# A change to a kernel

A Trainium2 kernel in raw Bass. Each change is traced through the code before it is run; then its result is given, and at the end why.

## The inputs

From the reference program:

~~~python
D_MODEL = 1024
BATCH = 1
SEQ = 1024
DEPTH = 2
DEC_BATCH = 8
DEC_SEQ = 1
PAST_LEN = 2048
PAGE_SIZE = 128
HEAD_DIM = 64
CONV_WIDTH = 256
CONV_K = 3
MLA_HEADS = 8
Q_RANK = 256
KV_RANK = 128
QK_NOPE = 64
QK_ROPE = 32
V_DIM = 64
ROPE_THETA = 10000.0
Q_BLOCK = 128
MLSTM_HEADS = 4
MLSTM_DH = 64
MLSTM_WIDTH = MLSTM_HEADS * MLSTM_DH
MLSTM_CHUNK = 64
MIX_WIDTH = CONV_WIDTH + MLA_HEADS * V_DIM + MLSTM_WIDTH
N_MIX_HEADS = MIX_WIDTH // HEAD_DIM
N_IN = 3 * CONV_WIDTH + Q_RANK + KV_RANK + QK_ROPE + 4 * MLSTM_WIDTH + 2 * MLSTM_HEADS
N_GROUPS = 4
EXPERTS_PER_GROUP = 8
N_EXPERTS = N_GROUPS * EXPERTS_PER_GROUP
TOP_K = 2
D_EXPERT = 256
MOE_BLOCK = 128
D_PLE = 256
DN_ALPHA = (2 * DEPTH) ** 0.25
DN_BETA = (8 * DEPTH) ** -0.25
LN_EPS = 1e-5
RMS_EPS = 1e-6
kernel_name = "hymba_conv_mla_mlstm_hmoe_step"
~~~

The reference program's inputs, by name, type and shape:

~~~text
x_prompt: float32 [1, 1024, 1024]
x_sample: float32 [8, 1, 1024]
cache_ckv: float32 [2, 160, 128, 128]
cache_krope: float32 [2, 160, 128, 32]
state_conv: float32 [2, 8, 2, 256]
state_mlstm_C: float32 [2, 8, 4, 64, 64]
state_mlstm_n: float32 [2, 8, 4, 64]
state_mlstm_m: float32 [2, 8, 4]
page_table: int32 [8, 16]
p_prompt: float32 [2, 1, 1024, 256]
p_sample: float32 [2, 8, 1, 256]
ln0_g: float32 [1024]
ln0_b: float32 [1024]
w_in: float32 [2, 1024, 2216]
conv_w: float32 [2, 3, 256]
q_norm_g: float32 [2, 256]
w_uq: float32 [2, 256, 768]
kv_norm_g: float32 [2, 128]
w_ukv: float32 [2, 128, 1024]
mlstm_gate_b: float32 [2, 8]
mix_norm_g: float32 [2, 1024]
w_out: float32 [2, 1024, 1024]
ln1_g: float32 [2, 1024]
ln1_b: float32 [2, 1024]
w_group: float32 [2, 1024, 4]
b_group: float32 [2, 4]
w_expert: float32 [2, 1024, 32]
b_expert: float32 [2, 32]
e_gate: float32 [2, 32, 1024, 256]
e_up: float32 [2, 32, 1024, 256]
e_down: float32 [2, 32, 256, 1024]
w_pe: float32 [2, 256, 1024]
w_pg: float32 [2, 1024, 1024]
ln2_g: float32 [2, 1024]
ln2_b: float32 [2, 1024]
~~~

## The kernel

This version passes the check below. Parts that the changes do not touch are left out, as marked.

~~~python
from contextlib import ExitStack, nullcontext
import concourse.bass as bass
from concourse import mybir
F32 = mybir.dt.float32
I32 = mybir.dt.int32
ALU = mybir.AluOpType
ACT = mybir.ActivationFunctionType
AX = mybir.AxisListType
ds = bass.ds
P = 128
D = 1024
KC = D // P
SEQ, DECB, PAST = 1024, 8, 2048
DEPTH = 2
TP = SEQ // P
# ... lines 16 to 19 left out
CONVW, QR, KVR, ROPE, NOPE, VD = 256, 256, 128, 32, 64, 64
H, QK = 8, 96
HALF = ROPE // 2
NH, DH, MW = 4, 64, 256
# ... lines 24 to 32 left out
SCALE = float(QK) ** -0.5
PAGES, PAGE = PAST // P, P
# ... lines 35 to 37 left out
def tile_turns(eng, tiles=NT):
# ... lines 39 to 43 left out
class Steps:
    def __init__(self, eng, sem, turn, steps):
        self.eng, self.sem, self.base, self.steps, self.n = eng, sem, turn * steps, steps, 0
    def did(self, ins):
        self.n += 1
        ins.then_inc(self.sem, 1)
    def wait(self):
        self.eng.wait_ge(self.sem, self.base + self.n)
    def end(self):
        assert self.n == self.steps, (self.n, self.steps)
class Phase:
    def __init__(self, nc):
        self.nc, self.sems = nc, []
# ... lines 57 to 60 left out
    def sb(self, name, shape, dt=F32):
        return self.ctx.enter_context(self.nc.sbuf_tensor(name, shape, dt))
    def ps(self, name, shape, dt=F32):
        return self.ctx.enter_context(self.nc.psum_tensor(name, shape, dt))
    def sem(self, name):
        s = self.ctx.enter_context(self.nc.semaphore(name))
        self.sems.append(s.num)
        return s
    def sem2(self, name):
        return [self.sem(f"{name}{i}") for i in range(2)]
# ... lines 71 to 80 left out
def rows(t, n=P):
    return ds(t * P, n)
def of_layer(ap, layer):
    inner = "abcd"[:len(ap.shape) - 1]
    return ap[ds(layer, 1)].rearrange(f"l {' '.join(inner)} -> (l {inner[0]}) {' '.join(inner[1:])}")
def row_of_layer(ap, layer):
    return ap[ds(layer, 1), :].broadcast_to([P, ap.shape[1]])
def layer_norm_steps(dve, st, x, stats, mv, rstd_in, hold):
    st.did(dve.bn_stats(stats[:, 0, :], x[:, 0:512]))
    st.did(dve.bn_stats(stats[:, 1, :], x[:, 512:1024]))
    st.wait()
    dve.memset(hold, 0.0)
    st.did(dve.bn_aggr(mv, stats[:, :, :]))
    st.wait()
# ... lines 95 to 101 stand in the diff
        self.ckv = ph.sb("pc_ckv", [P, DECB * PAGES, LX])
        self.kr = ph.sb("pc_kr", [P, DECB * PAGES, ROPE])
        self.table_loaded = ph.sem("table_loaded")
        self.pages_loaded = [ph.sem(f"pages_loaded{i}") for i in range(3)]
    def load(self, eng, d, layer, first, count, phase):
        n_phys = d["cache_ckv"].shape[1]
        with eng.Fori(0, count) as p:
            page = eng.value_load(self.table[0:1, ds(first + p, 1)], min_val=0, max_val=n_phys - 1)
            eng.dma_start(self.ckv[:, ds(first + p, 1), 0:KVR].rearrange("k o n -> k (o n)"),
                          d["cache_ckv"][ds(layer, 1), ds(page, 1)].rearrange("l g k n -> (l g k) n")).then_inc(self.pages_loaded[phase], 16)
            eng.dma_start(self.kr[:, ds(first + p, 1), :].rearrange("k o n -> k (o n)"),
                          d["cache_krope"][ds(layer, 1), ds(page, 1)].rearrange("l g k n -> (l g k) n")).then_inc(self.pages_loaded[phase], 16)
Z_CHUNKS = [(c, min(512, N_IN - c)) for c in range(0, N_IN, 512)]
NZ = len(Z_CHUNKS)
R_SLOTS = 3
def stream_and_project(nc, d, layer, ident):
# ... lines 118 to 121 left out
    with Phase(nc) as ph:
# ... lines 123 to 128 left out
        base = ph.sb(f"{name}_base", [P, R_SLOTS, D])
# ... lines 130 to 143 left out
        tp = [ph.ps(f"{name}_tp{i}", [P, 4, P]) for i in range(2)]
        zp = [ph.ps(f"{name}_zp{i}", [P, 512]) for i in range(NZ)]
        gains, z_stored = ph.sem("gains"), ph.sem2("z_stored")
        loaded, stored = ([ph.sem(f"{n}{i}") for i in range(R_SLOTS)] for n in ("loaded", "stored"))
# ... lines 148 to 150 left out
        tp_done, xT_ready, z_done, z_ready, z_ended = (ph.sem(n) for n in ("tp_done", "xT_ready", "z_done", "z_ready", "z_ended"))
        def projecting(eng):
            return nullcontext() if entry else eng.If(layer + 1 < LAYERS)
        with nc.Block() as block:
            @block.sync
            def _(sp):
                def load(t):
                    if t >= R_SLOTS:
                        sp.wait_ge(free, t - R_SLOTS + 1)
                    sp.dma_start(base[:, t % R_SLOTS, :], d["x_all" if entry else "BASE"][rows(t)]).then_inc(loaded[t % R_SLOTS], 16)
# ... lines 161 to 166 left out
                for t in range(NT):
                    if t + R_SLOTS < NT:
                        load(t + R_SLOTS)
                    with projecting(sp):
                        sp.wait_ge(z_ready, NZ * (t + 1))
                        sp.dma_start(d["Z"][ds(PAD + t * P, P)], z[:, t % 2, :]).then_inc(z_stored[t % 2], 16)
# ... lines 173 to 177 left out
            def _(pool):
                if entry:
# ... lines 180 to 184 left out
                    pool.dma_start(d["Y"][SEQ:ROWS], zero[:, 0:D]).then_inc(zero_stored, 16)
# ... lines 186 to 199 left out
            def _(pe):
                def transposes(t):
                    pe.wait_ge(o_ready, t + 1)
                    if t >= 1:
                        pe.wait_ge(xT_ready, 2 * t)
                    for c in range(KC):
                        last = pe.transpose(tp[c // 4][:, c % 4, :], o[:, t % R_SLOTS, c::KC], ident[:, :])
                        if c % 4 == 3:
                            last.then_inc(tp_done, 1)
# ... lines 209 to 225 left out
            def _(act):
# ... lines 227 to 234 left out
                def copy_transposes(t):
                    for n in range(2):
                        act.wait_ge(tp_done, 2 * t + n + 1)
# ... lines 238 to 263 left out
            def _(dve):
# ... lines 265 to 307 left out
def mla_prepare(nc, d, layer, ident, cache):
    with Phase(nc) as ph:
# ... lines 310 to 329 left out
        qT = ph.sb("mp_qT", [QK, 2, H, P])
        kT = ph.sb("mp_kT", [QK, 2, H, P])
        v = ph.sb("mp_v", [P, 2, H * VD])
        tp = ph.ps("mp_tp", [P, 4, P])
# ... lines 334 to 340 left out
        w_split, lat_ready, tp_done = ph.sem("w_split"), ph.sem("lat_ready"), ph.sem("tp_done")
# ... lines 342 to 345 left out
        with nc.Block() as block:
            @block.sync
            def _(sp):
# ... lines 349 to 361 left out
            def _(act):
                def squares_of(t):
                    act.wait_ge(ms_ready, t + 1)
                    act.activation(sq[:, 0:QR], of_tile(zq, t, 0, QR), ACT.Square, accum_out=ss[:, 0:1]).then_inc(squares, 1)
                    act.wait_ge(squares, 2 * t + 1)
                    act.activation(sq[:, 0:KVR], of_tile(zq, t, QR, QR + KVR), ACT.Square, accum_out=ss[:, 1:2]).then_inc(squares, 1)
                    act.wait_ge(ms_ready, t + 2)
                    act.activation(sd[:, :], ms[:, :], ACT.Sqrt).then_inc(sd_ready, 1)
                def queries_out(t, s, r):
                    act.wait_ge(q_stored[s], 16 * (r + 1))
                    for n in range(2):
                        act.wait_ge(qt_done, 2 * t + n + 1)
                        act.activation(qT[:, s, 4 * n:4 * n + 4, :], qtp[n][:, :, :], ACT.Copy).then_inc(qT_ready, 1)
                    act.wait_ge(qT_ready, 2 * t + 2)
                    act.dma_start(d["QT"][:, :, rows(t)].rearrange("h p n -> p h n"), qT[:, s]).then_inc(q_stored[s], 16)
                def turn(t, s, r, first, last_tile):
# ... lines 378 to 381 left out
                    for n in range(2):
                        act.wait_ge(q_done, 2 * t + n + 1)
                        act.activation(q[:, 4 * n:4 * n + 4, :], qp[n][:, :, :], ACT.Copy).then_inc(q_copied, 1)
                    act.wait_ge(kv_done, 2 * t + 2)
                    act.wait_ge(kv_stored[s], 16 * (3 * r + 1))
                    act.activation(v[:, s, :], vp[:, :], ACT.Copy).then_inc(v_ready, 1)
                    act.wait_ge(kT_ready, 3 * t + 4)
                    act.dma_start(d["KT"][:, :, rows(t)].rearrange("h p n -> p h n"), kT[:, s]).then_inc(kv_stored[s], 16)
                    act.wait_ge(v_ready, t + 2)
                    act.dma_start(d["V"][rows(t)], v[:, s, :]).then_inc(kv_stored[s], 16)
# ... lines 392 to 400 left out
                act.activation(wuk[:, :, :], wukv[:, :, 0:NOPE], ACT.Copy).then_inc(w_split, 1)
                act.activation(wuv[:, :, :], wukv[:, :, NOPE:], ACT.Copy).then_inc(w_split, 1)
# ... lines 403 to 410 left out
            def _(dve):
# ... lines 412 to 436 left out
                def turn(t, s, r, first, last_tile):
                    st = Steps(dve, r_steps, t, ROTATE_STEPS)
                    dve.wait_ge(tp_done, t + 1)
                    dve.tensor_copy(cT[:, s, :, :], tp[:, 0:3, :]).then_inc(cT_ready, 1)
# ... lines 441 to 445 left out
                    for n in range(2):
                        dve.wait_ge(kv_done, 2 * t + 1)
                        dve.tensor_copy(kT[0:NOPE, s, 4 * n:4 * n + 4, :], ktp[n][:, :, :]).then_inc(kT_ready, 1)
# ... lines 449 to 469 left out
                skewed_turns(dve, turn)
            @block.tensor
            def _(pe):
# ... lines 473 to 478 left out
                def turn(t, s, r, first, last_tile):
                    pe.wait_ge(lat_ready, t + 1)
                    for c in range(2):
                        pe.transpose(tp[:, c, :], cqn[:, c * P:(c + 1) * P], ident[:, :])
                    pe.transpose(tp[:, 2, :], ckvn[:, s, :], ident[:, :])
                    pe.transpose(tp[0:QK, 3, :], kpad[:, s, :], ident[:, :]).then_inc(tp_done, 1)
                    if not first:
                        queries(t - 1)
                    pe.wait_ge(cT_ready, t + 1)
                    for n in range(2):
                        for c in range(2):
                            last = pe.matmul(qp[n][:, :, :].rearrange("p h n -> p (h n)"), cT[:, s, c, :], wuq[:, c, 4 * QK * n:4 * QK * (n + 1)],
# ... lines 491 to 493 left out
                    for h in range(H):
                        last = pe.matmul(ktp[h // 4][:, h % 4, :], wuk[:, h, :], cT[:, s, 2, :], start=True, stop=True)
                    last.then_inc(kv_done, 1)
                    pe.wait_ge(v_ready, t + 1)
                    pe.matmul(vp[:, :], cT[:, s, 2, :], wuv[:, :, :].rearrange("p h n -> p (h n)"), start=True, stop=True).then_inc(kv_done, 1)
                pe.wait_ge(w_loaded, 32)
# ... lines 500 to 531 stand in the diff
        cb = ph.sb("cv_b", [P, CONVW])
        u = ph.sb("cv_u", [P, 3, CONVW])
        yc = ph.sb("cv_y", [P, CONVW])
        past = ph.sb("cv_past", [DECB, 2, CONVW])
        cv_w, cv_in, cv_out, cv_state = (d["sw"][n] for n in ("cv_w", "cv_in", "cv_out", "cv_state"))
        cv, paced = ph.sem("cv"), ph.sem("paced")
        with nc.Block() as block:
# ... lines 539 to 662 stand in the diff
                pool.dma_start(cwr[:, :, :].rearrange("p k n -> p (k n)"),
                               d["conv_w"].rearrange("l k n -> l (k n)")[ds(layer, 1), :].broadcast_to([P, 3 * CONVW])).then_inc(cv_w, 16)
                pool.wait_ge(cv_w, 16 * (layer + 1))
                pool.sem_inc(paced, 1)
                def gated(st, n):
                    for k in range(3):
                        st.did(pool.tensor_tensor(yc[0:n, :] if k == 0 else cch[0:n, k, 0:CONVW], u[0:n, k, :], cwr[0:n, k, :], ALU.mult))
                    for k in range(1, 3):
                        st.wait()
                        st.did(pool.tensor_tensor(yc[0:n, :], yc[0:n, :], cch[0:n, k, 0:CONVW], ALU.add))
# ... lines 673 to 675 left out
                with pool.Fori(0, TP) as t:
                    st = Steps(pool, cv, t, 9)
                    for k in range(3):
                        pool.dma_start(cch[:, k, :], d["Z"][ds(t * P + k, P), C_CC:C_CC + 2 * CONVW]).then_inc(cv_in, 16)
                    pool.dma_start(cb[:, :], d["Z"][ds(PAD + t * P, P), C_CB:C_CB + CONVW]).then_inc(cv_in, 16)
                    pool.wait_ge(cv_in, IN_ALL * layer + 64 * (t + 1))
                    for k in range(3):
                        st.did(pool.tensor_tensor(u[:, k, :], cch[:, k, 0:CONVW], cch[:, k, CONVW:], ALU.mult))
                    st.wait()
                    gated(st, P)
                    st.end()
                    pool.dma_start(d["Y"][rows(t), 0:CONVW], yc[:, :]).then_inc(cv_out, 16)
# ... lines 688 to 693 left out
                pool.dma_start(cch[0:DECB, 2, :], d["Z"][s0:s0 + DECB, C_CC:C_CC + 2 * CONVW]).then_inc(cv_in, 16)
                pool.dma_start(cb[0:DECB, :], d["Z"][s0:s0 + DECB, C_CB:C_CB + CONVW]).then_inc(cv_in, 16)
# ... lines 696 to 702 left out
                pool.dma_start(d["Y"][SEQ:SEQ + DECB, 0:CONVW], yc[0:DECB, :]).then_inc(cv_out, 16)
# ... lines 704 to 709 left out
def mlstm_prompt(nc, d, layer, ident, cache, sample):
    with Phase(nc) as ph:
# ... lines 712 to 733 left out
        qT = ph.sb("ml_qT", [DH, 2, NH, P])
        qsT = ph.sb("ml_qsT", [DH, 2, NH, P])
        kT = ph.sb("ml_kT", [DH, 2, NH, P])
# ... lines 737 to 748 left out
        pg = [ph.ps(f"ml_pg{i}", [P, 512]) for i in range(3)]
        pa = ph.ps("ml_pa", [P, NH, P])
        pqk = ph.ps("ml_pqk", [P, NH, P])
        pn = ph.ps("ml_pn", [P, NH, VX])
        pu = ph.ps("ml_pu", [DH, NH, VX])
        px = ph.ps("ml_px", [P, 512])
        loaded0, x_loaded, y_stored = ph.sem("loaded0"), ph.sem2("x_loaded"), ph.sem2("y_stored")
        g_tp, g_steps, g_act, g_cols = ph.sem("g_tp"), ph.sem("g_steps"), ph.sem("g_act"), ph.sem("g_cols")
        v_steps, x_free, scaled, tp_done = ph.sem("v_steps"), ph.sem("x_free"), ph.sem("scaled"), ph.sem("tp_done")
        qT_ready, kT_ready, a_done, e_ready = ph.sem("qT_ready"), ph.sem("kT_ready"), ph.sem("a_done"), ph.sem("e_ready")
        d_ready, s_ready, n_done, u_done = ph.sem("d_ready"), ph.sem("s_ready"), ph.sem("n_done"), ph.sem("u_done")
        st_ready, den_ready, y_ready, so_ready = ph.sem("st_ready"), ph.sem("den_ready"), ph.sem("y_ready"), ph.sem("so_ready")
        carry_ready, so_loaded, b_done = ph.sem("carry_ready"), ph.sem("so_loaded"), ph.sem("b_done")
        final, out_done = ph.sem("final"), ph.sem("out_done")
        def chunks(eng, turn):
            with eng.Fori(0, TP // 2 - 1) as r:
                for s in range(2):
                    turn(2 * r + s, s, r, False)
            for s in range(2):
                turn(TP - 2 + s, s, TP // 2 - 1, s == 1)
        with nc.Block() as block:
            @block.sync
            def _(sp):
# ... lines 772 to 774 left out
                sp.dma_start(maskT[:, :], d["c_causalT"]).then_inc(loaded0, 16)
                sp.dma_start(so[:, :, :, :].rearrange("p c h n -> p c (h n)"),
                             d["Z"][PAD:PAD + SEQ, C_MO:C_MO + MW].rearrange("(c p) n -> p c n", p=P)).then_inc(so_loaded, 16)
                sample.load(sp, d, layer)
                with sp.Fori(0, TP // 2) as r:
                    for s in range(2):
# ... lines 781 to 787 stand in the diff
                sp.dma_start(of_layer(d["m_p"], layer).rearrange("(h o) -> h o", o=1), m[:, SEQ - 1:SEQ]).then_inc(out_done, 16)
                sp.wait_ge(out_done, 48)
            @block.gpsimd
            def _(pool):
                sample.clear(pool)
            @block.tensor
            def _(pe):
# ... lines 795 to 810 left out
                def transposes(t, s, r):
                    pe.wait_ge(x_loaded[s], 16 * (r + 1))
                    pe.wait_ge(scaled, t + 1)
                    for h in range(NH):
                        last = pe.matmul(pa[:, h, :], headrow[:, h, :], a[:, ds(t * P, P)], start=True, stop=True)
                    last.then_inc(a_done, 1)
                    for h in range(NH):
                        pe.transpose(pg[0][0:DH, h * P:(h + 1) * P], x[:, s, h * DH:(h + 1) * DH], ident[:, :])
                    for h in range(NH):
                        pe.transpose(pg[1][0:DH, h * P:(h + 1) * P], qs[:, s, h, :], ident[:, :])
                    for h in range(NH):
                        last = pe.transpose(pg[2][0:DH, h * P:(h + 1) * P], ks[:, s, h, :], ident[:, :])
                    last.then_inc(tp_done, 1)
                def turn(t, s, r, last_chunk):
# ... lines 825 to 847 left out
            def _(dve):
# ... lines 849 to 902 left out
                def scale(v, t, s, r):
# ... lines 904 to 914 left out
                def decay_and_keys(t, s):
                    dve.wait_ge(a_done, t + 1)
                    dve.tensor_tensor(e[:, s], pa[:, :, :], maskT[:, :].unsqueeze(1).broadcast_to([P, NH, P]), ALU.add).then_inc(e_ready, 1)
                    dve.wait_ge(tp_done, t + 1)
                    dve.tensor_copy(kT[:, s], pg[2][0:DH, :].rearrange("p (h n) -> p h n", h=NH)).then_inc(kT_ready, 1)
                def turn(t, s, r, last_chunk):
# ... lines 921 to 963 left out
            def _(act):
# ... lines 965 to 990 left out
                def turn(t, s, r, last_chunk):
                    if not last_chunk:
                        ahead(t + 1, 1 - s)
                    act.wait_ge(n_done, t + 3)
                    act.activation(den[:, :], pn[:, :, DH], ACT.Abs).then_inc(den_ready, 1)
                    act.wait_ge(y_ready, t + 1)
                    act.dma_start(d["Y"][rows(t), CONVW + H * VD:], y[:, s, :]).then_inc(y_stored[s], 16)
# ... lines 998 to 1003 left out
class StepInputs:
    def __init__(self, ph):
        self.g = ph.sb("ms_g", [BHN, G_ALL])
        self.rep = ph.sb("ms_rep", [BHN, P])
        self.v = ph.sb("ms_v", [P, VR])
        self.o = ph.sb("ms_o", [P, VR])
        self.C = ph.sb("ms_C", [P, VR, DH])
        self.loaded = ph.sem("step_loaded")
    def load(self, eng, d, layer):
# ... lines 1013 to 1027 left out
class OutputInputs:
    def __init__(self, ph):
        self.wout = ph.sb("op_wout", [P, KC, D])
        self.wpg = ph.sb("op_wpg", [P, KC, D])
        self.y = ph.sb("op_y", [P, 2, D])
        self.mixg = ph.sb("op_mixg", [P, D])
        self.mixg_loaded = ph.sem("mixg_loaded")
        self.wout_loaded, self.wpg_loaded, self.y_loaded = ph.sem("wout_loaded"), ph.sem("wpg_loaded"), ph.sem2("y_loaded")
# ... lines 1036 to 1039 left out
class SampleInputs:
    def __init__(self, ph):
        self.wukv = ph.sb("sa_wukv", [P, H, NOPE + VD])
        self.qTs = ph.sb("sa_qT", [QK, H, DECB])
        self.cn = ph.sb("sa_cn", [P, KVR])
        self.krn = ph.sb("sa_krn", [DECB, ROPE])
        self.own = ph.sb("sa_own", [P, 2, DECB])
        self.qlat = ph.sb("sa_qlat", [P, DECB, 32])
        self.qrd = ph.sb("sa_qrd", [P, DECB, 4, 32])
        self.krnT = ph.sb("sa_krnT", [P, DECB])
        self.loaded = ph.sem("sa_loaded")
        self.cleared = ph.sem("sa_cleared")
# ... lines 1052 to 1057 left out
    def load(self, eng, d, layer):
        eng.dma_start(self.wukv[:, :, :].rearrange("p h n -> p (h n)"), of_layer(d["w_ukv"], layer)).then_inc(self.loaded, 16)
        eng.dma_start(self.qTs[:, :, :], d["QT"][:, :, SEQ:SEQ + DECB].rearrange("h p n -> p h n")).then_inc(self.loaded, 16)
        eng.dma_start(self.krn[:, :], of_layer(d["krope_all"], layer)[SEQ:SEQ + DECB]).then_inc(self.loaded, 16)
        eng.wait_ge(self.cleared, 5)
        eng.dma_start(self.cn[0:DECB, :], of_layer(d["ckv_all"], layer)[SEQ:SEQ + DECB]).then_inc(self.loaded, 16)
        for j in range(4):
            for g in range(2):
                b = 4 * g + j
                eng.dma_start(self.own[32 * j:32 * j + H, g, :], d["c_own"][:, b * H:(b + 1) * H].rearrange("k h -> h k"), allow_slow_non_contiguous=True).then_inc(self.loaded, 16)
# ... lines 1068 to 1070 left out
def sample_attention(nc, d, layer, ident, cache, step, sample):
# ... lines 1072 to 1075 left out
    NCH = PAGES + 1
    place = {r: n for n, r in enumerate(SA_ROUNDS)}
    with Phase(nc) as ph:
        S = ph.sb("sa_S", [P, 2, SK])
# ... lines 1080 to 1084 left out
        pT = ph.sb("sa_pT", [P, NCH, P])
        mxp = ph.sb("sa_mxp", [P, 2, 5])
        mx = ph.sb("sa_mx", [P, 2])
        nmx = ph.sb("sa_nmx", [P, 2])
        total = ph.sb("sa_total", [P, 2])
        inv = ph.sb("sa_inv", [P, 2])
        on = ph.sb("sa_on", [P, 2, KVR])
# ... lines 1092 to 1097 left out
        prep, q_ready, tp_done, out_dve, out_act = (ph.sem(n) for n in ("prep", "q_ready", "tp_done", "out_dve", "out_act"))
        sc_done, S_ready, steps, mx_ready, p_ready = (ph.sem(n) for n in ("sc_done", "S_ready", "steps", "mx_ready", "p_ready"))
        o_done, on_ready, oT_done, ol_ready = (ph.sem(n) for n in ("o_done", "on_ready", "oT_done", "ol_ready"))
        S_padded = ph.sem("S_padded")
        att_done, att_ready, out_done = (ph.sem(n) for n in ("att_done", "att_ready", "out_done"))
        with nc.Block() as block:
            @block.sync
            def _(sp):
# ... lines 1106 to 1110 left out
            def _(pool):
                pool.memset(S[:, :, PAST + DECB:], 0.0).then_inc(S_padded, 1)
            @block.tensor
            def _(pe):
                def turned(r):
# ... lines 1116 to 1129 left out
                    if kind == "T":
                        for j in range(4):
                            first = (4 * g + j) * PAGES + 4 * n
# ... lines 1133 to 1137 left out
                def scores(i):
                    g, n = divmod(i, 4)
                    r = place["T", i]
                    pe.wait_ge(out_dve, 3 * r + 3)
                    pe.wait_ge(out_act, 2 * r + 2)
                    if i >= 2:
                        pe.wait_ge(S_ready, i - 1)
                    out = scp[i % 2]
                    for j in range(4):
                        pe.matmul(out[32 * j:32 * j + 32, :], qlat[:, 4 * g + j, :], cT[:, i % 2, j].rearrange("p c n -> p (c n)"),
                                  start=True, stop=False, skip_group_check=True)
                    for c in range(4):
                        for j in range(4):
                            last = pe.matmul(out[32 * j:32 * j + 32, c * P:(c + 1) * P], qrd[:, 4 * g + j, c, :], krT[:, i % 2, j, :],
                                             start=False, stop=True, skip_group_check=True)
                    last.then_inc(sc_done, 1)
                def weighted(g):
                    r = place["W", g]
                    pe.wait_ge(out_dve, 3 * r + 3)
                    pe.wait_ge(out_act, 2 * r + 2)
                    if g:
                        pe.wait_ge(on_ready, g)
                    for k in range(NCH):
                        for j in range(4):
                            src = cn[:, :] if k == PAGES else ckv[:, (4 * g + j) * PAGES + k, :]
                            last = pe.matmul(misc[32 * j:32 * j + 32, 0:KVR], pT[:, k, 32 * j:32 * j + 32], src,
                                             start=(k == 0), stop=(k == PAGES), skip_group_check=True)
                    last.then_inc(o_done, 1)
# ... lines 1166 to 1207 left out
            def _(dve):
                st = Steps(dve, steps, 0, 0)
                def copied(r):
# ... lines 1211 to 1226 left out
                def maximum(i):
                    g, n = divmod(i, 4)
                    dve.wait_ge(S_ready, i + 1)
                    st.did(dve.tensor_reduce(mxp[:, g, n:n + 1], S[:, g, n * 512:(n + 1) * 512], AX.X, ALU.max))
                    if n == 3:
                        st.wait()
                        st.did(dve.tensor_reduce(mx[:, g:g + 1], mxp[:, g, :], AX.X, ALU.max))
                        st.wait()
                        dve.tensor_scalar(nmx[:, g:g + 1], mx[:, g:g + 1], -SCALE, None, ALU.mult).then_inc(mx_ready, 1)
                def normalised(g):
                    dve.wait_ge(p_ready, g + 1)
                    st.did(dve.reciprocal(inv[:, g:g + 1], total[:, g:g + 1]))
                    st.wait()
                    dve.wait_ge(o_done, g + 1)
                    dve.tensor_scalar(on[:, g, :], misc[:, 0:KVR], inv[:, g:g + 1], None, ALU.mult).then_inc(on_ready, 1)
# ... lines 1242 to 1280 left out
            def _(act):
                def copied(r):
# ... lines 1283 to 1297 left out
                def exponentials(g):
                    act.wait_ge(mx_ready, g + 1)
                    act.activation(S[:, g, 0:PAST + DECB], S[:, g, 0:PAST + DECB], ACT.Exp, bias=nmx[:, g:g + 1], scale=SCALE,
                                   accum_out=total[:, g:g + 1]).then_inc(p_ready, 1)
# ... lines 1302 to 1315 left out
def mlstm_sample(nc, d, layer, ident, step, out):
    g, rep, v, o, C, loaded = step.g, step.rep, step.v, step.o, step.C, step.loaded
    with Phase(nc) as ph:
# ... lines 1319 to 1328 left out
        repd, steps, acts, out_done = ph.sem("repd"), ph.sem("steps"), ph.sem("acts"), ph.sem("out_done")
        ready = ph.sem("ready")
        col = lambda i: c[:, i:i + 1]
        with nc.Block() as block:
            @block.sync
            def _(sp):
# ... lines 1335 to 1345 left out
            def _(pe):
# ... lines 1347 to 1349 left out
            def _(act):
# ... lines 1351 to 1362 left out
            def _(dve):
# ... lines 1364 to 1414 left out
def output_and_route(nc, d, layer, ident, out, h1):
    w_tok, dx = d["sb_weight"], d["sb_row"]
    wout, wpg, mixg, y, y_loaded = out.wout, out.wpg, out.mixg, out.y, out.y_loaded
    with Phase(nc) as ph:
# ... lines 1419 to 1425 left out
        pT = ph.sb("op_pT", [P, 2, 2, P])
        sq = ph.sb("op_sq", [P, D])
        sig = ph.sb("op_sig", [P, D])
        base = ph.sb("op_base", [P, D])
# ... lines 1430 to 1438 left out
        tp = [ph.ps(f"op_tp{i}", [P, 4, P]) for i in range(2)]
# ... lines 1440 to 1445 left out
        steps, sq_done, ms_ready, sd_done = (ph.sem(n) for n in ("steps", "sq_done", "ms_ready", "sd_done"))
        y_ready, tp_done, T_dve, T_act, o_done = (ph.sem(n) for n in ("y_ready", "tp_done", "T_dve", "T_act", "o_done"))
# ... lines 1448 to 1454 left out
        before = ph.sb("ro_before", [P, P])
# ... lines 1456 to 1765 left out
SLOTS = 4
# ... lines 1767 to 1795 left out
        tp = [ph.ps(f"ex_tp{i}", [P, 4, P]) for i in range(2)]
# ... lines 1797 to 1800 left out
        loaded = [ph.sem(f"loaded{i}") for i in range(SLOTS)]
        stored = ph.sem2("stored")
        slot_free, tp_done, xT_dve, gu_done = (ph.sem(n) for n in ("slot_free", "tp_done", "xT_dve", "gu_done"))
# ... lines 1804 to 1855 left out
                def transposes(b, s, r):
                    pe.wait_ge(loaded[s], 64 * (r + 1))
                    pe.wait_ge(xT_dve, 2 * b + 2)
                    for c in range(KC):
                        last = pe.transpose(tp[c // 4][:, c % 4, :], x[:, s, c::KC], ident[:, :])
                        if c % 4 == 3:
                            last.then_inc(tp_done, 1)
# ... lines 1863 to 1945 left out
        ident = ctx.enter_context(nc.sbuf_tensor("ident", [P, P], F32))
# ... lines 1947 to 1979 left out
    inv = (np.float32(10000.0) ** (-np.arange(HALF, dtype=np.float32) / np.float32(HALF))).astype(np.float32)
# ... lines 1981 to 2009 left out
    pp, ps = np.asarray(inputs["p_prompt"])[:, 0], np.asarray(inputs["p_sample"])[:, :, 0]
# ... lines 2011 to 2034 left out
~~~

## The check

Each version is built for the chip and then run in the instruction-level simulator with its race detector on. The run must end, and the outputs must be finite and agree with the reference within bounds. A version can fail by a data race, a semaphore race, a deadlock, NaN or inf, wrong values, a read of memory that it has not written, or a refusal by the build. The simulator fills memory that was never written with NaN and refuses most reads of bytes that still belong to an earlier tile.

## Change 1, to the kernel above

~~~diff
--- before.py
+++ after.py
@@ -95,7 +95,7 @@
     st.did(dve.tensor_scalar(rstd_in, mv[:, 1:2], LN_EPS, None, ALU.add))
 LX = KVR
 class PagedCache:
-    COUNTS = (32, 9 * H, 3 * TP)
+    COUNTS = (32, 7 * H, 5 * TP)
     assert sum(COUNTS) == DECB * PAGES
     def __init__(self, ph):
         self.table = ph.sb("pc_table", [1, DECB * PAGES], I32)
@@ -500,32 +500,50 @@
                 pe.wait_ge(w_split, 3)
                 skewed_turns(pe, turn)
                 queries(NT - 1)
+PAIRS = H // 2
+AT_ORDER = [(7, 0), (6, 1), (5, 2), (4, 3)]
+AT_AHEAD = 3
+AT_UNITS = [(j, s, qb) for j in range(PAIRS) for turn in AT_ORDER for s in range(2) for qb in turn]
+class TurnedGroups:
+    def __init__(self):
+        self.of_unit, self.of_output = {}, {}
+        count = [0, 0]
+        for n in range(len(AT_UNITS) + 2):
+            if n < len(AT_UNITS):
+                _, s, qb = AT_UNITS[n]
+                parts = [(1, range(0, 4)), (0, range(4, qb + 1))] if qb >= 4 else [(1 - s, range(0, qb + 1))]
+                self.of_unit[n] = [(e, count[e] + (0 if k == 0 or parts[0][0] != e else 1), blocks) for k, (e, blocks) in enumerate(parts)]
+                for e, _ in parts:
+                    count[e] += 1
+            if n >= 2 and AT_UNITS[n - 2][1] == 1:
+                self.of_output[n - 2] = count[0]
+                count[0] += 1
 def attention(nc, d, layer, ident, cache):
-    units = [(s, qb) for s in range(2) for qb in range(TP)]
-    n_units = len(units)
-    groups = [[range(g, min(g + 4, qb + 1)) for g in range(0, qb + 1, 4)] for _, qb in units]
-    first_group = [sum(len(g) for g in groups[:u]) for u in range(n_units)]
-    n_groups = sum(len(g) for g in groups)
-    n_even, n_odd = (n_groups + 1) // 2, n_groups // 2
+    units, turned = AT_UNITS, TurnedGroups()
+    finished = lambda n: 0 <= n < len(units) and units[n][1] == 1
+    order = {n: i for i, n in enumerate(n for n in range(len(units)) if finished(n))}
     with Phase(nc) as ph:
-        qT = ph.sb("at_qT", [QK, 2, SEQ])
-        kT = ph.sb("at_kT", [QK, 2, SEQ])
-        v = ph.sb("at_v", [P, 2, TP, VD])
+        qT = ph.sb("at_qT", [QK, 2, 2, SEQ])
+        kT = ph.sb("at_kT", [QK, 2, 2, SEQ])
+        v = ph.sb("at_v", [P, 2, TP, 2 * VD])
         mask = ph.sb("at_mask", [P, P])
-        probs = ph.sb("at_p", [P, 2, SEQ])
-        pT = ph.sb("at_pT", [P, 2, TP, P])
-        mx = ph.sb("at_mx", [P, 2])
-        nmx = ph.sb("at_nmx", [P, 2])
-        total = ph.sb("at_total", [P, 2])
-        inv = ph.sb("at_inv", [P, 2])
-        y = ph.sb("at_y", [P, 2, TP, VD])
-        sc = [ph.ps(f"at_s{i}", [P, SEQ]) for i in range(2)]
+        wide = [[ph.sb(f"at_{name}{s}{size}", [P, 4 * (2 - size), P]) for s in range(2)] for name in ("p", "pT") for size in range(2)]
+        probs, pT = wide[0:2], wide[2:4]
+        mx = ph.sb("at_mx", [P, 4])
+        nmx = ph.sb("at_nmx", [P, 4])
+        total = ph.sb("at_total", [P, 4])
+        inv = ph.sb("at_inv", [P, 2, 2, 2])
+        oT = ph.sb("at_oT", [P, 2, P])
+        y = ph.sb("at_y", [P, 2, TP, 2 * VD])
+        sc = [ph.ps(f"at_s{i}", [P, SEQ]) for i in range(2)] + [ph.ps("at_s2", [P, 512])]
         tp = [ph.ps(f"at_tp{i}", [P, 4, P]) for i in range(2)]
-        op = [ph.ps(f"at_o{i}", [P, VD]) for i in range(2)]
+        op = ph.ps("at_o", [P, P])
         mask_loaded, loaded, y_stored = ph.sem("mask_loaded"), ph.sem2("loaded"), ph.sem2("y_stored")
-        head_free, s_done, steps, mx_ready = ph.sem("head_free"), ph.sem("s_done"), ph.sem("steps"), ph.sem("mx_ready")
-        p_ready, tp_done, pT_dve, pT_act = ph.sem("p_ready"), ph.sem("tp_done"), ph.sem("pT_dve"), ph.sem("pT_act")
-        o_done, y_ready = ph.sem("o_done"), ph.sem("y_ready")
+        s_done, steps, mx_ready, p_ready = ph.sem("s_done"), ph.sem("steps"), ph.sem("mx_ready"), ph.sem("p_ready")
+        tp_done, copied = ph.sem2("tp_done"), ph.sem2("copied")
+        o_done, oT_ready, y_ready = ph.sem("o_done"), ph.sem("oT_ready"), ph.sem("y_ready")
+        scores_of = lambda n: sc[2] if units[n][2] < 4 else sc[units[n][1]]
+        small = lambda n: int(units[n][2] < 4)
         cw = ph.sb("cv_w", [P, CONVW, 3])
         cwr = ph.sb("cv_wr", [P, 3, CONVW])
         cch = ph.sb("cv_cch", [P, 3, 2 * CONVW])
@@ -539,124 +557,138 @@
             @block.sync
             def _(sp):
                 sp.dma_start(mask[:, :], d["c_causal"]).then_inc(mask_loaded, 16)
-                with sp.Fori(0, H // 2) as j:
-                    for s in range(2):
-                        head = 2 * j + s
-                        sp.wait_ge(head_free, head + 1)
-                        sp.dma_start(qT[:, s, :], d["QT"][ds(head, 1), :, 0:SEQ].rearrange("h p n -> (h p) n")).then_inc(loaded[s], 16)
-                        sp.dma_start(kT[:, s, :], d["KT"][ds(head, 1), :, 0:SEQ].rearrange("h p n -> (h p) n")).then_inc(loaded[s], 16)
-                        sp.dma_start(v[:, s, :, :], d["V"][0:SEQ, ds(head * VD, VD)].rearrange("(b p) n -> p b n", p=P)).then_inc(loaded[s], 16)
-                        cache.load(sp, d, layer, cache.COUNTS[0] + 9 * head, 9, 1)
-            def pair_turns(eng, turn):
-                with eng.Fori(0, H // 2 - 1) as j:
-                    turn(j, False)
-                turn(H // 2 - 1, True)
+                for j in range(PAIRS):
+                    if j >= 2:
+                        sp.wait_ge(o_done, 8 * (j - 1))
+                    sp.dma_start(qT[:, j % 2], d["QT"][2 * j:2 * j + 2, :, 0:SEQ].rearrange("h p n -> p h n")).then_inc(loaded[j % 2], 16)
+                    sp.dma_start(kT[:, j % 2], d["KT"][2 * j:2 * j + 2, :, 0:SEQ].rearrange("h p n -> p h n")).then_inc(loaded[j % 2], 16)
+                    sp.dma_start(v[:, j % 2], d["V"][0:SEQ, 2 * j * VD:(2 * j + 2) * VD].rearrange("(b p) n -> p b n", p=P)).then_inc(loaded[j % 2], 16)
+                    if j:
+                        cache.load(sp, d, layer, cache.COUNTS[0] + 14 * (j - 1), 14 if j < PAIRS - 1 else 28, 1)
             @block.tensor
             def _(pe):
-                def scores(j, n):
-                    s, qb = units[n % n_units]
-                    if qb == 0:
-                        pe.wait_ge(loaded[s], 48 * (j + n // n_units + 1))
+                def scores(n):
+                    j, s, qb = units[n]
+                    pe.wait_ge(loaded[j % 2], 48 * (j // 2 + 1))
+                    before = n - (2 if small(n) else 4)
+                    if before >= 0:
+                        pe.wait_ge(p_ready, before + 1)
                     keys = (qb + 1) * P
                     for c in range(0, keys, 512):
-                        last = pe.matmul(sc[n % 2][:, c:min(c + 512, keys)], qT[:, s, qb * P:(qb + 1) * P],
-                                         kT[:, s, c:min(c + 512, keys)], start=True, stop=True)
+                        last = pe.matmul(scores_of(n)[:, c:min(c + 512, keys)], qT[:, j % 2, s, qb * P:(qb + 1) * P],
+                                         kT[:, j % 2, s, c:min(c + 512, keys)], start=True, stop=True)
                     last.then_inc(s_done, 1)
-                def turn(j, last_turn):
-                    for n, (s, qb) in enumerate(units):
-                        pe.wait_ge(p_ready, j * n_units + n + 1)
-                        for g, blocks in enumerate(groups[n]):
-                            m = first_group[n] + g
-                            if m % 2 == 0:
-                                pe.wait_ge(pT_dve, j * n_even + m // 2 + 1)
-                            else:
-                                pe.wait_ge(pT_act, j * n_odd + m // 2 + 1)
-                            for kb in blocks:
-                                last = pe.transpose(tp[m % 2][:, kb % 4, :], probs[:, n % 2, kb * P:(kb + 1) * P], ident[:, :])
-                            last.then_inc(tp_done, 1)
-                        if not (last_turn and n + 2 >= n_units):
-                            scores(j, n + 2)
-                        pe.wait_ge(y_ready, j * n_units + n + 1)
-                        for g, blocks in enumerate(groups[n]):
-                            m = first_group[n] + g
-                            if m % 2 == 0:
-                                pe.wait_ge(pT_dve, j * n_even + m // 2 + 2)
-                            else:
-                                pe.wait_ge(pT_act, j * n_odd + m // 2 + 2)
-                            for kb in blocks:
-                                last = pe.matmul(op[n % 2][:, :], pT[:, n % 2, kb, :], v[:, s, kb, :], start=(kb == 0), stop=(kb == qb))
-                        last.then_inc(o_done, 1)
-                scores(0, 0)
-                scores(0, 1)
-                pair_turns(pe, turn)
+                def transposes(n):
+                    pe.wait_ge(p_ready, n + 1)
+                    for e, k, blocks in turned.of_unit[n]:
+                        if k:
+                            pe.wait_ge(copied[e], k)
+                        for kb in blocks:
+                            last = pe.transpose(tp[e][:, kb % 4, :], probs[small(n)][units[n][1]][:, kb, :], ident[:, :])
+                        last.then_inc(tp_done[e], 1)
+                def weighted(n):
+                    j, _, qb = units[n]
+                    for m in (n - 2, n):
+                        for e, k, _ in turned.of_unit[m]:
+                            pe.wait_ge(copied[e], k + 1)
+                    if order[n]:
+                        pe.wait_ge(oT_ready, order[n])
+                    for kb in range(qb + 1):
+                        for s in range(2):
+                            last = pe.matmul(op[s * VD:(s + 1) * VD, :], v[:, j % 2, kb, s * VD:(s + 1) * VD], pT[small(n)][s][:, kb, :],
+                                             start=(kb == 0), stop=(kb == qb), skip_group_check=True)
+                    last.then_inc(o_done, 1)
+                def output_turned(n):
+                    k = turned.of_output[n]
+                    pe.wait_ge(oT_ready, order[n] + 1)
+                    pe.wait_ge(copied[0], k)
+                    pe.transpose(tp[0][:, 0, :], oT[:, order[n] % 2, :], ident[:, :]).then_inc(tp_done[0], 1)
+                for n in range(AT_AHEAD):
+                    scores(n)
+                for n in range(len(units) + 2):
+                    if n < len(units):
+                        transposes(n)
+                    if n + AT_AHEAD < len(units):
+                        scores(n + AT_AHEAD)
+                    if finished(n - 2):
+                        output_turned(n - 2)
+                    if finished(n - 1):
+                        weighted(n - 1)
             @block.vector
             def _(dve):
-                dve.sem_inc(head_free, 2)
-                dve.sem_inc(pT_dve, 1)
-                dve.sem_inc(y_ready, 2)
+                st = Steps(dve, steps, 0, 0)
                 dve.wait_ge(mask_loaded, 16)
-                def maximum(st, j, n):
-                    s, qb = units[n % n_units]
-                    dve.wait_ge(s_done, j * n_units + n + 1)
-                    diag = sc[n % 2][:, qb * P:(qb + 1) * P]
+                def maximum(n):
+                    qb, k = units[n][2], n % 4
+                    out = scores_of(n)
+                    dve.wait_ge(s_done, n + 1)
+                    diag = out[:, qb * P:(qb + 1) * P]
                     st.did(dve.tensor_tensor(diag, diag, mask[:, :], ALU.add))
                     st.wait()
-                    st.did(dve.tensor_reduce(mx[:, n % 2:n % 2 + 1], sc[n % 2][:, 0:(qb + 1) * P], AX.X, ALU.max))
-                    st.wait()
-                    dve.tensor_scalar(nmx[:, n % 2:n % 2 + 1], mx[:, n % 2:n % 2 + 1], -SCALE, None, ALU.mult).then_inc(mx_ready, 1)
-                def turn(j, last_turn):
-                    st = Steps(dve, steps, j, 3 * n_units)
-                    st.base = st.base + 4
-                    for n, (s, qb) in enumerate(units):
-                        for g, blocks in enumerate(groups[n]):
-                            m = first_group[n] + g
-                            if m % 2 == 0:
-                                dve.wait_ge(tp_done, j * n_groups + m + 1)
-                                dve.tensor_copy(pT[:, n % 2, blocks[0]:blocks[-1] + 1, :], tp[0][:, 0:len(blocks), :]).then_inc(pT_dve, 1)
-                        dve.wait_ge(p_ready, j * n_units + n + 1)
-                        st.did(dve.reciprocal(inv[:, n % 2:n % 2 + 1], total[:, n % 2:n % 2 + 1]))
+                    st.did(dve.tensor_reduce(mx[:, k:k + 1], out[:, 0:(qb + 1) * P], AX.X, ALU.max))
+                    st.wait()
+                    dve.tensor_scalar(nmx[:, k:k + 1], mx[:, k:k + 1], -SCALE, None, ALU.mult).then_inc(mx_ready, 1)
+                def copies(n):
+                    for e, k, blocks in turned.of_unit[n]:
+                        if e == 0:
+                            dve.wait_ge(tp_done[0], k + 1)
+                            dve.tensor_copy(pT[small(n)][units[n][1]][:, blocks[0]:blocks[-1] + 1, :],
+                                            tp[0][:, blocks[0] % 4:blocks[-1] % 4 + 1, :]).then_inc(copied[0], 1)
+                def normalised(n):
+                    j, _, qb = units[n]
+                    if qb == AT_ORDER[0][0] and j >= 2:
+                        dve.wait_ge(y_stored[j % 2], 16 * (j // 2))
+                    dve.wait_ge(tp_done[0], turned.of_output[n] + 1)
+                    dve.tensor_tensor(y[:, j % 2, qb, :].rearrange("p (s n) -> p s n", s=2), tp[0][:, 0, :].rearrange("p (s n) -> p s n", s=2),
+                                      inv[:, n // 4 % 2, small(n), :].unsqueeze(2).broadcast_to([P, 2, VD]), ALU.mult).then_inc(copied[0], 1)
+                    dve.sem_inc(y_ready, 1)
+                for n in range(AT_AHEAD):
+                    maximum(n)
+                for n in range(len(units) + 2):
+                    if n < len(units):
+                        copies(n)
+                        dve.wait_ge(p_ready, n + 1)
+                        st.did(dve.reciprocal(inv[:, n // 4 % 2, small(n), units[n][1]:units[n][1] + 1], total[:, n % 4:n % 4 + 1]))
                         st.wait()
-                        if not (last_turn and n + 2 >= n_units):
-                            maximum(st, j, n + 2)
-                        if qb == 0:
-                            dve.wait_ge(y_stored[s], 16 * (j + 1))
-                        dve.wait_ge(o_done, j * n_units + n + 1)
-                        dve.tensor_scalar(y[:, s, qb, :], op[n % 2][:, :], inv[:, n % 2:n % 2 + 1], None, ALU.mult).then_inc(y_ready, 1)
-                        if qb == TP - 1:
-                            dve.sem_inc(head_free, 1)
-                first = Steps(dve, steps, 0, 4)
-                for n in range(2):
-                    maximum(first, 0, n)
-                first.end()
-                pair_turns(dve, turn)
+                    if n + AT_AHEAD < len(units):
+                        maximum(n + AT_AHEAD)
+                    if finished(n - 2):
+                        normalised(n - 2)
             @block.scalar
             def _(act):
-                act.sem_inc(pT_act, 1)
+                def exponentials(n):
+                    _, s, qb = units[n]
+                    k = n % 4
+                    act.wait_ge(mx_ready, n + 1)
+                    act.activation(probs[small(n)][s][:, 0:qb + 1, :].rearrange("p b n -> p (b n)"), scores_of(n)[:, 0:(qb + 1) * P], ACT.Exp,
+                                   bias=nmx[:, k:k + 1], scale=SCALE, accum_out=total[:, k:k + 1]).then_inc(p_ready, 1)
+                def copies(n):
+                    for e, k, blocks in turned.of_unit[n]:
+                        if e == 1:
+                            act.wait_ge(tp_done[1], k + 1)
+                            act.activation(pT[small(n)][units[n][1]][:, blocks[0]:blocks[-1] + 1, :],
+                                           tp[1][:, blocks[0] % 4:blocks[-1] % 4 + 1, :], ACT.Copy).then_inc(copied[1], 1)
+                def output_out(n):
+                    act.wait_ge(o_done, order[n] + 1)
+                    act.activation(oT[:, order[n] % 2, :], op[:, :], ACT.Copy).then_inc(oT_ready, 1)
+                def pair_stored(j):
+                    act.wait_ge(y_ready, 8 * (j + 1))
+                    act.dma_start(d["Y"][0:SEQ, CONVW + 2 * j * VD:CONVW + (2 * j + 2) * VD].rearrange("(b p) n -> p b n", p=P),
+                                  y[:, j % 2]).then_inc(y_stored[j % 2], 16)
+                for n in range(AT_AHEAD):
+                    exponentials(n)
+                for n in range(len(units) + 2):
+                    if n < len(units):
+                        copies(n)
+                    if n + AT_AHEAD < len(units):
+                        exponentials(n + AT_AHEAD)
+                    if finished(n - 1):
+                        output_out(n - 1)
+                    if n % 16 == 2 and n > 2:
+                        pair_stored(n // 16 - 1)
+                pair_stored(PAIRS - 1)
                 for s in range(2):
-                    act.sem_inc(y_stored[s], 16)
-                def exponentials(j, n):
-                    s, qb = units[n % n_units]
-                    act.wait_ge(mx_ready, j * n_units + n + 1)
-                    act.activation(probs[:, n % 2, 0:(qb + 1) * P], sc[n % 2][:, 0:(qb + 1) * P], ACT.Exp,
-                                   bias=nmx[:, n % 2:n % 2 + 1], scale=SCALE, accum_out=total[:, n % 2:n % 2 + 1]).then_inc(p_ready, 1)
-                def turn(j, last_turn):
-                    for n, (s, qb) in enumerate(units):
-                        for g, blocks in enumerate(groups[n]):
-                            m = first_group[n] + g
-                            if m % 2 == 1:
-                                act.wait_ge(tp_done, j * n_groups + m + 1)
-                                act.activation(pT[:, n % 2, blocks[0]:blocks[-1] + 1, :], tp[1][:, 0:len(blocks), :], ACT.Copy).then_inc(pT_act, 1)
-                        if not (last_turn and n + 2 >= n_units):
-                            exponentials(j, n + 2)
-                        if qb == TP - 1:
-                            act.wait_ge(y_ready, j * n_units + n + 3)
-                            act.dma_start(d["Y"][0:SEQ, ds(CONVW + (2 * j + s) * VD, VD)].rearrange("(b p) n -> p b n", p=P),
-                                          y[:, s, :, :]).then_inc(y_stored[s], 16)
-                exponentials(0, 0)
-                exponentials(0, 1)
-                pair_turns(act, turn)
-                for s in range(2):
-                    act.wait_ge(y_stored[s], 16 * (H // 2 + 1))
+                    act.wait_ge(y_stored[s], 16 * PAIRS // 2)
             @block.gpsimd
             def _(pool):
                 IN_ALL = 64 * TP + 48
@@ -781,7 +813,7 @@
                         t = 2 * r + s
                         sp.wait_ge(x_free, t + 1)
                         sp.dma_start(x[:, s, :], d["Z"][ds(PAD + t * P, P), C_MQ:C_MQ + 3 * MW]).then_inc(x_loaded[s], 16)
-                        cache.load(sp, d, layer, cache.COUNTS[0] + cache.COUNTS[1] + 3 * t, 3, 2)
+                        cache.load(sp, d, layer, cache.COUNTS[0] + cache.COUNTS[1] + 5 * t, 5, 2)
                 sp.wait_ge(final, 1)
                 sp.dma_start(of_layer(d["C_p"], layer).rearrange("h v e -> v h e"), cT[0:DH, :, :]).then_inc(out_done, 16)
                 sp.dma_start(of_layer(d["n_p"], layer).rearrange("(o h) e -> o h e", o=1), cT[DH:VX, :, :]).then_inc(out_done, 16)
~~~

### Trace

1. The diff, in order.
 - `COUNTS` becomes `(32, 7 * H, 5 * TP)`.
 - New `AT_UNITS` and `TurnedGroups` hold the unit order and the group numbers on `tp[0]` and `tp[1]`.
 - Buffers: `qT`, `kT`, `v` and `y` hold a head pair in two slots. `probs` and `pT` split by size and by s. `mx`, `nmx` and `total` have 4 columns; `inv` and `oT` change shape or are new. PSUM holds `sc` (three tensors), `tp` (two) and one `op`.
 - Semaphores: `tp_done` and `copied` are pairs; `oT_ready` is new.
 - PE, DVE and ACT streams are unrolled over 64 units, SP's over the 4 head pairs.
 - The mLSTM page load becomes 5 per chunk.

2. Counts. 32 + 56 + 40 = 128 = 8 × 16, so the assert holds. SP loads offset 0 count 14 (j=1), 14 count 14 (j=2), 28 count 28 (j=3), which is 56. The mLSTM loads cover 5·0 to 5·7+4, which is 40. Every page has exactly one load.

3. Space. PSUM is 2+2+1+1+1+1 = 8 banks, exactly full. Per-partition SBUF growth: `qT` 8, `kT` 8, `v` 4, `probs` 4, `pT` 4, `oT` 1 and `y` 4 KiB, about 33 KiB. Printed tensors give about 74 for attention, 19 for convolution and 80.5 for the page cache, near 174 KiB against about 208. Other live tensors are not all printed.

4. Unit order. Units 0 to 3 are (s0,qb7), (s0,qb0), (s1,qb7), (s1,qb0). Even n is big, odd n is small, and the last unit 63 is (3,1,3). A score tensor returns at n+2 (small) or n+4 (big), matching `before = n - (2 if small(n) else 4)`. Unit 3 waits `p_ready >= 2`, the exponential of unit 1, the previous user of `sc[2]`. That exponential follows `mx_ready`, hence the DVE reads. No bank is shared.

5. Can `exponentials(n + 3)` overwrite probabilities still being transposed? Its slot belonged to n−1. It waits for `mx_ready` of n+3, hence `s_done` of `scores(n + 3)`, which PE issues after `transposes(n - 1)`. The Trainium skill says matmuls complete in program order, so the slot is free.

6. Group numbers. Big units put blocks 0–3 on `tp[1]` and 4..qb on `tp[0]`; small ones use `tp[1 - s]`. `count[0]` also counts each turned output, after the groups of unit n, just as PE runs `transposes(n)` then `output_turned(n - 2)` and DVE runs `copies(n)` then `normalised(n - 2)`. Each write to `tp[e]` waits `copied[e] >= k`, all earlier readers. Each slice `blocks[0] % 4:blocks[-1] % 4 + 1` spans what was written: qb=7 gives 0:4, qb=4 gives 0:1.

7. `pT` reuse. `weighted(2)` runs in PE trip 3 and reads the copies of units 0 and 2, awaited through `copied[e] >= k + 1`. The next write to the s=0 big slot is `copies(4)`, gated by `tp_done` of transposes issued in trip 4, after `weighted(2)`. It closes.

8. Values and legality. `op[s*64:s*64+64]` receives v.T @ pT, 64 value dimensions by 128 queries. The two open groups occupy different quadrants, so their start flags do not clear each other. ACT copies `op` to `oT`; the next `weighted` waits `oT_ready >= order[n]`. An `oT` slot returns two outputs later, behind an earlier PE transpose. The transpose gives queries by (s, vd), and `inv[:, n // 4 % 2, small(n), :]` holds both heads' reciprocals, returning after 8 units. The DVE multiply has one PSUM input.

9. Loads. j=2 waits `o_done >= 8`: all eight outputs of pair 0, after its scores and `v` reads. `loaded[0]` then goes 48 to 96, after its 48 waits have passed. `total` column n%4 is rewritten only after `maximum(n + 4)`, which DVE issues after the awaited reciprocal of n.

10. Deadlock? ACT trip n+1 runs `exponentials(n + 4)` before `output_out(n)`. From ACT, those scores need only work that it issues earlier. `output_turned(n)` in PE trip n+2 needs ACT's trip n+1. `normalised(n)` follows in DVE trip n+2. The final trips 64 and 65 drain `weighted(63)` and `output_turned(63)`. No cycle appears.

11. Publication of `y`. The multiply ends `.then_inc(copied[0], 1)`, then stands `dve.sem_inc(y_ready, 1)` with no wait between. ACT waits only `y_ready >= 8 * (j + 1)` before its DMA from `y[:, j % 2]`. Does `y_ready` mean the write landed? The Trainium skill says a semaphore increment on a separate sequencer instruction can fire while the preceding engine instruction is still in flight; an increment on the producer marks completion.

12. Pair 0 by hand: `pair_stored(0)` is in ACT trip 18, after `exponentials(21)`. That exponential needs `scores(21)`, which follows PE's `transposes(18)`, whose `tp[0]` part waits `copied[0]` past output 15. The real completion count therefore orders pairs 0, 1 and 2 (trips 18, 34, 50) by this detour.

13. Pair 3: `pair_stored(PAIRS - 1)` follows the loop. The last exponential is `exponentials(63)` in trip 60, and trips 64 and 65 run no exponential. DVE trip 65 issues the multiply for unit 63 into `y[:, 1, 3, :]`, then raises `y_ready` to 32. ACT's remaining wait is that 32. Nobody waits on `copied[0]` after this output, so the DMA read of that block is unordered with the write. The removed code attached `y_ready` to the producing `tensor_scalar`, and its old `sem_inc(head_free, 1)` released buffers whose PE readers `o_done` already covered.

14. Other y waits: `normalised` waits `y_stored[j % 2] >= 16 * (j // 2)` at qb=7 for j≥2, and the tail waits 32. Those hold.

15. Weighing: arithmetic, slots and banks close. The one opening is the final DMA of pair 3 against the last DVE multiply, since `y_ready` comes from a separate increment. The forecast is a data race on `y`, with a pass possible if that increment is modelled as following the engine's completion.

Verdict before the run: it fails with a data race (chance of passing: 35 in 100).

### Result

The version failed with a data race.

~~~text
RaceCondition: Single-core race (core 0)
READ(at_y) without proper synchronization with prior op WRITE(at_y) which is DVE instruction #607, but this READ is only synchronized with DVE instructions through #606. The current op is SDMA packets on HWDGE queue of Activation (qActDynamicHW) engines 0,1,2,3,4,5,6,7,8,9,10,11,12,13,14,15 (#62 on engine 0).
Prior Instruction I-4115 : DVE TensorTensor wait:S[tp_done0]>=80 out=[dt.float32@at_y_set+1408:[[2048, 128], [1, 128]]] in=[dt.float32@at_tp0_set:[[512, 128], [1, 128]], dt.float32@at_inv_set+6:[[8, 128], [1, 2], [0, 64]]] op=AluOpType.mult  update:S[copied0]++1
Current Instruction I-4414 : ACT DMACopy wait:S[y_ready]>=32 out=[dt.float32@scratch_Y_set+640:[[1024, 128], [131072, 8], [1, 128]]] in=[dt.float32@at_y_set+1024:[[2048, 128], [128, 8], [1, 128]]] queue=qActDynamicHW mode=Copy oob_is_err=True cce_op=AluOpType.bypass single_packet=False ant_dge_precooked=True  update:S[y_stored1]+=16
~~~

## Trying a fix

Step 13 found it: DVE #607 is the multiply of unit 63 (+1408 = 1024 + 3·128, slot 1, block 3). It updates only `copied0`, while I-4414 waits `y_ready` >= 32 from the separate `sem_inc`. A wait for `copied[0]` before that increment makes it publish a finished write.

~~~diff
--- before.py
+++ after.py
@@ -642,4 +642,5 @@
                     dve.tensor_tensor(y[:, j % 2, qb, :].rearrange("p (s n) -> p s n", s=2), tp[0][:, 0, :].rearrange("p (s n) -> p s n", s=2),
                                       inv[:, n // 4 % 2, small(n), :].unsqueeze(2).broadcast_to([P, 2, VD]), ALU.mult).then_inc(copied[0], 1)
+                    dve.wait_ge(copied[0], turned.of_output[n] + 1)
                     dve.sem_inc(y_ready, 1)
                 for n in range(AT_AHEAD):
~~~

Pair totals on `copied[0]` are 8 big groups, 4 small and 8 outputs, 20 each, so the last wait asks for 80, which the multiply itself supplies. DVE waits on its own earlier instruction, so no deadlock or uncounted increment arises, and all 32 increments then follow finished writes. The remaining risk lies after this DMA: the page counts and the later phases, which partly stand in left-out lines. Chance of passing: 89 in 100.

The patched version passed the check.

The pass confirms that a completion-backed wait before `sem_inc(y_ready, 1)` orders the last DMA read after the multiply; the patched version was not run on a chip. It cures the fault. It waits after each of the 32 multiplies, where one wait per pair, before its last increment, would do. A wait on `copied[0]` for one more than `turned.of_output` of the pair's last unit could also stand in `pair_stored`, in place of the one on `y_ready`.

## Why change 1 failed

The rule is from the Trainium skill's PSUM page: a sequencer increment waits for dispatch, not completion, while an increment on the producer fires at completion. Before the change, `y_ready` was attached to the `tensor_scalar` that wrote `y`, so ACT's wait for it covered the write.

On a chip the DMA may read stale bytes by the same rule; DMA start-up time may often hide it (not run).

The trace in hindsight. The forecast was right, and by the real cause. Steps 11 to 13 decided it: the separate increment, the detour that orders pairs 0 to 2, and its absence for unit 63. Recounted: `transposes(18)` needs `copied[0] >= 21`, made of 20 for pair 0 and one for unit 16, so output 15 is covered. The last exponential is in trip 60, and 8·4 gives 32.

The doubt left in step 15, whether the increment might be modelled as following completion, is settled: the checker does not take it so. The patched version supports the other closures in the simulator only.

To carry over. When a rewrite moves a ready signal from the producing instruction to a separate `sem_inc`, check each waiter for another completion-backed path, above all the last one, where no later work supplies it.
